# A change to a kernel

A Trainium2 kernel in Tile. Each change is traced through the code before it is run; then its result is given, and at the end why.

## The inputs

From the reference program:

~~~python
D_MODEL = 1024
BATCH = 1
SEQ = 2048
DEPTH = 1
D_MIX = D_MODEL
DN_WIDTH = D_MIX // 2
DN_HEADS = 4
DN_HEAD_DIM = DN_WIDTH // DN_HEADS
CONV_K = 4
DN_CHUNK = 64
SGU_WIDTH = D_MIX - DN_WIDTH
SGU_GROUPS = 4
SGU_GROUP_DIM = SGU_WIDTH // SGU_GROUPS
SGU_CHUNK = 128
IN_COLS = 4 * DN_WIDTH + 2 * DN_HEADS + 2 * SGU_WIDTH
MOE_GROUPS = 8
EXPERTS_PER_GROUP = 8
N_EXPERTS = MOE_GROUPS * EXPERTS_PER_GROUP
TOP_K = 2
D_EXPERT = D_MODEL // 2
MOE_BLOCK = 128
DEEPNORM_ALPHA = (2.0 * DEPTH) ** 0.25
DEEPNORM_BETA = (8.0 * DEPTH) ** -0.25
LN_EPS = 1e-5
RMS_EPS = 1e-6
kernel_name = "hybrid_deltanet_sgu_hmoe_deepnorm"
_first_inputs = setup_inputs
_narrow_inputs = setup_inputs
~~~

The reference program's inputs, by name, type and shape:

~~~text
x: float32 [1, 2048, 1024]
w_in: float32 [1, 1024, 3080]
conv_w: float32 [1, 4, 1536]
a_log: float32 [1, 4]
dt_bias: float32 [1, 4]
dn_norm_w: float32 [1, 128]
sgu_ln_g: float32 [1, 512]
sgu_ln_b: float32 [1, 512]
w_spatial: float32 [1, 4, 128, 128]
b_spatial: float32 [1, 4, 128]
w_out: float32 [1, 1024, 1024]
ln1_g: float32 [1, 1024]
ln1_b: float32 [1, 1024]
w_router_group: float32 [1, 1024, 8]
b_router_group: float32 [1, 8]
w_router_expert: float32 [1, 1024, 64]
b_router_expert: float32 [1, 64]
w_gate: float32 [1, 64, 1024, 512]
w_up: float32 [1, 64, 1024, 512]
w_down: float32 [1, 64, 512, 1024]
ln2_g: float32 [1, 1024]
ln2_b: float32 [1, 1024]
~~~

## The kernel

This version passes the check below. Parts that the changes do not touch are left out, as marked.

~~~python
from contextlib import ExitStack
import numpy as np
import concourse.bass as bass
import concourse.tile as tile
from concourse import mybir
from concourse.masks import make_identity
F32 = mybir.dt.float32
FR = mybir.dt.float32r
BF = mybir.dt.bfloat16
I32 = mybir.dt.int32
U32 = mybir.dt.uint32
AF = mybir.ActivationFunctionType
OP = mybir.AluOpType
AX = mybir.AxisListType
PSUM = bass.MemoryType.PSUM
P = 128
D = 1024
S = 2048
NT = S // P
CH = 512
NCH = S // CH
TPC = CH // P
H = 4
KD = D // P
NE = 64
DE = 512
# ... lines 27 to 29 left out
NF, NPER, PLACES = 4, 5, "ppppBbppmmmmm"
PER = len(PLACES)
PAIR, MID = PLACES.count("p"), PLACES.count("m")
LAST = NPER * (1 + MID)
UNITS = NF + NPER * PER
RING = 12, 14
# ... lines 36 to 47 left out
def bc(ap, shape):
    return ap.to_broadcast(shape)
# ... lines 50 to 52 left out
class Threads:
# ... lines 54 to 56 left out
    def add(self, gen, prio, delay=0):
        s = [prio, self.t + delay, gen, True]
        self.side.append(s)
# ... lines 60 to 92 left out
class K:
    def __init__(self, tc, ins, out, scr):
        self.tc, self.nc, self.i, self.out, self.scr = tc, tc.nc, ins, out, scr
    def split(self, hi, lo, src, engine=None):
        nc = self.nc
        nc.scalar.activation(hi, src, AF.Copy)
# ... lines 99 to 104 left out
    def consts(self, pool):
        nc = self.nc
        self.ident = pool.tile([P, P], F32, name="ident")
        make_identity(nc, self.ident)
        self.half = pool.tile([P, 16], F32, name="half")
        nc.vector.memset(self.half, -0.5)
    def rpow(self, out, in_, w):
        self.nc.gpsimd.tensor_tensor(out, in_, self.half[:, :w], OP.pow)
    def mixer(self, base, keep, moe_load):
        tc, nc, I = self.tc, self.nc, self.i
        ident = self.ident
        hb = [P, H, P]
        CB = 16
        NB = P // CB
        W = TPC * H
        sh = [P, TPC, H]
# ... lines 121 to 123 left out
        def pool(ctx, name, bufs, side, space=None):
            kw = {"space": space} if space is not None else {}
            return ctx.enter_context(tc.tile_pool(name=name, bufs=bufs, side=side, reuse_waits="tile", **kw))
        fp = pool(right, "m_f", 4, "right")
        tp = pool(right, "m_t", 2, "right")
        sp = pool(right, "m_s", 2, "right")
        psall = ExitStack()
        psb = pool(psall, "m_pb", 4, "left", PSUM)
        psd = pool(psall, "m_pd", 4, "left", PSUM)
        cp = pool(left, "m_c", 1, "left")
        xp = pool(left, "m_x", 4, "left")
        wp = pool(left, "m_w", 2, "left")
        bp = pool(left, "m_b", 2, "left")
# ... lines 137 to 140 left out
        def mask(m):
            return bc(m.unsqueeze(1), hb)
        def rows(v):
            return bc(v.unsqueeze(2), hb)
        class Feed:
# ... lines 146 to 150 left out
            def load(f):
                while f.next_load < len(f.src) and f.next_load < f.next_split + f.depth:
# ... lines 153 to 156 left out
                    f.raw.append(rv)
                    f.next_load += 1
            def split(f):
                ap, n, width, dst = f.src[f.next_split]
                if dst is None:
                    hi = f.wp.tile([P, f.width], FR, tag="hi", bufs=f.parts, name="whi")[:, :n * width].rearrange("p (k n) -> p k n", k=n)
                    lo = f.wp.tile([P, f.width], FR, tag="lo", bufs=f.parts, name="wlo")[:, :n * width].rearrange("p (k n) -> p k n", k=n)
                else:
                    hi, lo = dst()
                f.load()
                self.split(hi, lo, f.raw.pop(0))
                f.out.append((hi, lo))
                f.next_split += 1
                f.load()
            def get(f):
                f.next_get += 1
                while f.next_split < min(f.limit, f.next_get + f.ahead):
                    f.split()
                return f.out.pop(0)
        GV = [(0, 4), (4, 4)]
        ORDER = list(range(16, 20)) + list(range(16))
        PART = [5, 15]
        for j in range(2):
            ORDER.insert(ORDER.index(PART[j]), 20 + j)
        def xtile():
            return (xp.tile([P, 2, CH], FR, tag="xh", name="xh"), xp.tile([P, 2, CH], FR, tag="xl", name="xl"))
        def pieces(c):
            xq = [(I["xT"][c, :, 2 * q:2 * q + 2, :], 2, CH, xtile) for q in range(4)]
            wv = [(I["w_v"][0, :, k:k + n, :], n, 260, None) for k, n in GV]
            pcs = [xq[0], wv[0], xq[1], xq[2], wv[1], xq[3]]
            pcs += [(I["w_v"][1, :, k:k + n, :], n, 260, None) for k, n in GV]
            for m in ORDER:
                pcs.append((I["w_out"][:, 2 * c + m - 20:2 * c + m - 19, :], 1, D, None) if m >= 20 else (I["w_q"][m], KD, P, None))
            return pcs
        def part_out(o, j):
            hi, lo = o.feed.get()
            nc.sync.dma_start(self.scr["w"][0][:, 2 * o.c + j, :], hi[:, 0, :].bitcast(F32))
            nc.sync.dma_start(self.scr["w"][1][:, 2 * o.c + j, :], lo[:, 0, :].bitcast(F32))
        feed = Feed(wp, [p for c in range(NCH) for p in pieces(c)], 3)
        feed.load()
        feed.split()
        feed.split()
        ones = cp.tile([P, P], F32, name="ones")
        nc.vector.memset(ones, 1.0)
        tri = cp.tile([P, P], F32, name="tri")
        nc.gpsimd.affine_select(tri, ones, pattern=[[1, P]], compare_op=OP.is_ge, fill=0.0,
                                base=0, channel_multiplier=-1)
        gts = cp.tile([P, P], F32, name="gts")
        nc.gpsimd.affine_select(gts, ones, pattern=[[-1, P]], compare_op=OP.is_gt, fill=0.0,
                                base=0, channel_multiplier=1)
        convw = cp.tile([P, 12, 4], F32, name="convw")
        nc.sync.dma_start(convw, I["conv_w"])
        alog = cp.tile([P, H], F32, name="alog")
        nc.sync.dma_start(alog, I["a_log"].partition_broadcast(P))
        dtb = cp.tile([P, H], F32, name="dtb")
        nc.sync.dma_start(dtb, I["dt_b"].partition_broadcast(P))
        sgg = cp.tile([P, H], F32, name="sgg")
        nc.sync.dma_start(sgg, I["sgu_g"])
        sgb = cp.tile([P, H], F32, name="sgb")
        nc.sync.dma_start(sgb, I["sgu_b"])
        dnw = cp.tile([P, 1], F32, name="dnw")
        nc.sync.dma_start(dnw, I["dn_w"])
        wsT = cp.tile(hb, F32, name="wsT")
        nc.sync.dma_start(wsT, I["w_sp"])
        cst = cp.tile(hb, F32, name="cst")
        nc.sync.dma_start(cst.rearrange("p g t -> p (g t)"), I["b_sp"].partition_broadcast(P))
        fill = bp.tile([P, CH + 3], I32, tag="pj", name="fill")[:, :CH]
        blk = {P: ones}
# ... lines 225 to 230 stand in the diff
        def setup():
            nc.gpsimd.affine_select(wsT, wsT, pattern=[[0, H], [1, P]], compare_op=OP.is_ge, fill=0.0,
                                    base=0, channel_multiplier=-1)
            nc.gpsimd.memset(fill, SENT)
            nc.vector.memset(carry, 0.0)
            nc.vector.memset(St[0], 0.0)
            nc.vector.memset(hpos, 0.5)
            for b in (16, 32, 64):
                t = cp.tile([P, P], F32, name=f"blk{b}")
                tv = t.rearrange("p (a c) -> p a c", c=b)
                nc.gpsimd.affine_select(tv, ones.rearrange("p (a c) -> p a c", c=b),
                                        pattern=[[-b, P // b], [0, b]], compare_op=OP.is_ge,
                                        fill=0.0, base=0, channel_multiplier=1)
# ... lines 244 to 249 stand in the diff
                nc.vector.tensor_tensor(t, t, gts, OP.mult)
                bm[b] = t
                for z in range(2):
                    hf[b, z] = cp.tile([P, 1], F32, name=f"hf{b}_{z}")
                nc.vector.tensor_reduce(hf[b, 1], t, AX.X, OP.max)
                nc.vector.tensor_scalar(hf[b, 0], hf[b, 1], -1.0, 1.0, op0=OP.mult, op1=OP.add)
            nc.gpsimd.affine_select(id16, bc(ones[:, 0:1].unsqueeze(2), [P, CB, CB]), pattern=[[1, CB], [-1, CB]],
                                    compare_op=OP.is_equal, fill=0.0, base=0, channel_multiplier=0)
            nc.scalar.activation(alog, alog, AF.Exp)
        def setup_cst():
            pr = psd.tile([P, 512], F32, tag="dn", name="prs")
            nc.tensor.matmul(pr, ones, wsT.rearrange("p g t -> p (g t)"), start=True, stop=True)
            for g in range(H):
                nc.vector.scalar_tensor_tensor(cst[:, g, :], pr[:, g * P:(g + 1) * P], sgb[:, g:g + 1], cst[:, g, :],
                                               OP.mult, OP.add)
        prefills = []
        tv = self.scr["tab"].rearrange("(p r) c -> p (r c)", p=P)
        for z in range(2):
            prefills.append((tv[:, z * 2048:(z + 1) * 2048], bc(fill.unsqueeze(1), [P, 4, 512])))
        def four(lhsT, rhs, name):
            p = psd.tile(hb, F32, tag="dn", name=name)
            for h in range(H):
                nc.tensor.matmul(p[:, h, :], lhsT(h), rhs(h), start=True, stop=True)
            return p
        def tfour(src, name):
            p = psd.tile(hb, F32, tag="dn", name=name)
            for h in range(H):
                nc.tensor.transpose(p[:, h, :], src(h), ident)
            return p
        def sumsq(pt, out4):
            sq = tp.tile(hb, F32, tag="ta", bufs=5, name="sq")
            nc.scalar.activation(sq, pt, AF.Square)
            nc.vector.tensor_reduce(out4, sq, AX.X, OP.add)
        class O:
            pass
        def xsl(t, k, s):
            return t[k // 2][:, k % 2, s]
        def xpiece(o, q):
            while len(o.xh) <= q:
                h, l = o.feed.get()
                o.xh.append(h), o.xl.append(l)
        def tokmajor(o, width, fin):
            ps = [psb.tile([P, 512], F32, tag="big", name="pz") for _ in range(TPC)]
            for k in range(KD):
                xpiece(o, k // 2)
                if k % 4 == 0:
                    hi, lo = o.feed.get()
                for t in range(TPC):
                    ts = slice(t * P, (t + 1) * P)
                    self.mm3(ps[t][:, :width], xsl(o.xh, k, ts), xsl(o.xl, k, ts), hi[:, k % 4, :], lo[:, k % 4, :],
                             k == 0, k == KD - 1)
                    yield 3 * width * 0.42
            for t in range(TPC):
                fin(t, ps[t])
        def chmajor(o, m, fin, last=False):
            if m in PART:
                part_out(o, PART.index(m))
            hi, lo = o.feed.get()
            if o.late is not None:
                o.late()
                o.late = None
            ps = psb.tile([P, 512], F32, tag="big", name="pm")
            for k in range(KD):
                self.mm3(ps, hi[:, k, :], lo[:, k, :], xsl(o.xh, k, slice(0, CH)), xsl(o.xl, k, slice(0, CH)),
# ... lines 314 to 318 left out
        def conv(o, m, out):
            def fin(ps):
                pj = bp.tile([P, CH + 3], F32, tag="pj", name="pj")
                nc.gpsimd.tensor_copy(pj[:, :3], carry[:, m, :])
                nc.scalar.activation(pj[:, 3:], ps, AF.Copy)
                nc.scalar.activation(out, ps, AF.Copy, scale=convw[:, m, 3:4])
# ... lines 325 to 335 left out
        def main_a(o, prev, side, done):
            if prev is not None:
                done(prev.vp)
            o.ba = sp.tile([P, TPC, 8], F32, tag="ba", name="ba", bufs=1)
            o.vg = [bp.tile([P, 512], F32, tag="kv", name="vg", bufs=5) for _ in range(TPC)]
# ... lines 341 to 354 left out
            o.uT = bp.tile([P, H, CH], F32, tag="G", name="uT", bufs=1)
# ... lines 356 to 360 left out
        def main_b(o, prev, side, done):
# ... lines 362 to 364 left out
            for h in range(H):
# ... lines 366 to 368 left out
                ks.append(bp.tile([P, CH], F32, tag="kv", name="kT", bufs=5))
# ... lines 370 to 373 left out
            for h in range(H):
# ... lines 375 to 377 left out
                v = bp.tile([P, CH], F32, tag="kv", name="vT", bufs=5)
                vs.append(v)
# ... lines 380 to 382 left out
            o.qT = [fp.tile([P, CH], F32, tag="qT", name="qT") for _ in range(H)]
# ... lines 384 to 389 left out
            o.zT = fp.tile([P, H, CH], F32, tag="zT", name="zT", bufs=1)
# ... lines 391 to 398 left out
        def gate_norm(o):
            o.mv, o.rs = [], []
            for t in range(TPC):
                mv = sp.tile([P, H, 2], F32, tag="mv", bufs=4, name="mv")
                for g in range(H):
                    st = sp.tile([P, 6], F32, tag="st", name="st")
                    nc.vector.bn_stats(st, o.vg[t][:, g * P:(g + 1) * P])
                    nc.vector.bn_aggr(mv[:, g, :], st)
                rs = sp.tile([P, H], F32, tag="rs", bufs=4, name="rs")
                nc.vector.tensor_scalar(rs, mv[:, :, 1], LN_EPS, None, op0=OP.add)
                self.rpow(rs, rs, H)
                o.mv.append(mv), o.rs.append(rs)
                yield 0, 500
            for t in range(TPC):
                for g in range(H):
                    gs = slice(g * P, (g + 1) * P)
# ... lines 415 to 417 left out
        def gating(o):
            for t in range(TPC):
                pm = four(lambda g: o.vg[t][:, g * P:(g + 1) * P], lambda g: wsT[:, g, :], "pmx")
                yt = tp.tile(hb, F32, tag="ta", bufs=5, name="yts")
# ... lines 422 to 425 left out
                nc.sync.dma_start(self.scr["yT"][o.c, :, 4:8, t * P:(t + 1) * P], yt)
        def gates(o):
            ba = o.ba
            g3 = sp.tile(sh, F32, tag="g3", name="g3", bufs=1)
            ab = sp.tile(sh, F32, tag="gab", name="gab", bufs=1)
            mx = sp.tile(sh, F32, tag="gmx", name="gmx", bufs=1)
            be = sp.tile(sh, F32, tag="be", name="be", bufs=1)
            bsq = o.bsq = sp.tile(sh, F32, tag="bsq", name="bsq", bufs=1)
            nc.vector.tensor_tensor(g3, ba[:, :, 4:8], bc(dtb.unsqueeze(1), sh), OP.add)
# ... lines 435 to 440 left out
            nc.vector.scalar_tensor_tensor(g3, ab, -1.0, bc(alog.unsqueeze(1), sh), OP.mult, OP.mult)
# ... lines 442 to 446 left out
            pg = psd.tile([P, 512], F32, tag="dn", name="pg")
            nc.tensor.matmul(pg[:, 0:16], tri, gf, start=True, stop=True)
            nc.tensor.matmul(pg[:, 16:32], gts, gf, start=True, stop=True)
            nc.tensor.matmul(pg[:, 32:48], ones, gf, start=True, stop=True)
            o.eg = sp.tile([P, 3, TPC, H], F32, tag="eg", name="eg")
# ... lines 452 to 454 left out
            for t in range(TPC):
                gm = tp.tile(hb, F32, tag="ta", bufs=5, name="gm")
                nc.vector.tensor_tensor(gm, mask(tri), rows(g3[:, t, :]), OP.mult)
                gms.append(gm)
            yield 500, 6500
            for t in range(TPC):
                yield from scanned(o, t)
                pd = psd.tile([P, 512], F32, tag="dn", name="pd")
                nc.tensor.matmul(pd, gts, gms[t].rearrange("p h i -> p (h i)"), start=True, stop=True)
                d = fp.tile(hb, F32, tag="dec", name="dec")
                nc.scalar.activation(d.rearrange("p h i -> p (h i)"), pd, AF.Exp)
                nc.gpsimd.affine_select(d, d, pattern=[[0, H], [1, P]], compare_op=OP.is_ge, fill=0.0,
                                        base=0, channel_multiplier=-1)
                o.dec.append(d)
                yield 860, 0
        def blocks(d):
            return d.rearrange("w b r s -> (b r) w s")
        def scanned(o, t):
            while o.prev is not None and o.prev.tiles <= t:
                yield 0, 500
        def after(s):
            while s[3]:
                yield 0, 500
        def ktrans(o, ks):
            o.kt = [fp.tile(hb, F32, tag="kt", name="kt") for _ in range(TPC)]
            rk = o.rk = sp.tile(sh, F32, tag="rk", name="rk", bufs=1)
            for t in range(TPC):
                yield from scanned(o, t)
                pt = tfour(lambda h: ks[h][:, t * P:(t + 1) * P], "ptk")
                nc.scalar.activation(o.kt[t], pt, AF.Copy)
                sumsq(pt, rk[:, t, :])
                yield 440, 5000
        def kprep(o):
            o.ktT = []
            G = o.G = bp.tile([P, TPC, H, P], F32, tag="G", name="G", bufs=1)
            Gc = sp.tile([P, W, CB], F32, tag="Gc", name="Gc", bufs=1)
            rk = o.rk
            rkf = rk.rearrange("p t h -> p (t h)")
            nc.vector.tensor_scalar(rkf, rkf, RMS_EPS, None, op0=OP.add)
            self.rpow(rkf, rkf, W)
            yield 0, 4000
            nc.vector.tensor_tensor(rkf, rkf, o.bsq.rearrange("p t h -> p (t h)"), OP.mult)
            for t in range(TPC):
                nc.vector.tensor_tensor(o.kt[t], o.kt[t], rows(rk[:, t, :]), OP.mult)
                if t % 2:
                    yield 0, 1500
            for t in range(TPC):
                p2 = tfour(lambda h: o.kt[t][:, h, :], "p2")
                kT = fp.tile(hb, F32, tag="ktT", name="ktT")
                nc.scalar.activation(kT, p2, AF.Copy)
                o.ktT.append(kT)
                yield 440, 500 if t < 3 else 0
            for t in range(TPC):
                kT = o.ktT[t]
                pk = four(lambda h: kT[:, h, :], lambda h: kT[:, h, :], "pk")
                nc.scalar.activation(G[:, t], pk, AF.Copy)
                gd = tp.tile(hb, F32, tag="ta", bufs=5, name="gd")
                nc.gpsimd.tensor_tensor(gd, G[:, t], mask(blk[CB]), OP.mult)
                nc.vector.tensor_reduce(Gc[:, t * H:(t + 1) * H, :], gd.rearrange("p h (b s) -> p h s b", s=CB), AX.X, OP.add)
                yield 870, 500 if t < 3 else 3000
            nc.sync.dma_start(blocks(self.scr["blk"][0]), Gc)
            yield 0, 3500
            L = sp.tile([P, CB, CB], F32, tag="L", name="L", bufs=1)
            nc.sync.dma_start(L, self.scr["blk"][0].rearrange("w b r s -> (w b) r s"))
            o.L = L
        def merge(o):
            yield 0, 5000
            Tt = sp.tile([P, CB, CB], F32, tag="Tt", name="Tt", bufs=1)
            nc.vector.tensor_copy(Tt, id16)
            pr = sp.tile([P, CB, CB], F32, tag="pr", name="pr", bufs=1)
            for i in range(1, CB):
                nc.vector.tensor_tensor(pr[:, :i, :i], Tt[:, :i, :i], bc(o.L[:, i:i + 1, :i], [P, i, i]), OP.mult)
                nc.vector.tensor_reduce(Tt[:, :i, i], pr[:, :i, :i], AX.X, OP.add, negate=True)
                yield 0, 1000
            Ti = sp.tile([P, CB, CB], F32, tag="L", name="Ti", bufs=1)
            nc.vector.tensor_copy(Ti, Tt.rearrange("p c i -> p i c"))
            XYc = []
            yield 0, 1000
# ... lines 533 to 568 stand in the diff
                    else:
                        N = o.T[t]
                    nc.vector.tensor_scalar(N[:, :, :b], X, hf[b, 0], None, op0=OP.mult)
                    nc.vector.scalar_tensor_tensor(N[:, :, b:], X, hf[b, 1], p2, OP.mult, OP.subtract)
                    X = N
# ... lines 574 to 585 stand in the diff
            for i in range(9 + TPC):
                for t in range(TPC):
                    if 0 <= i - t < 9:
                        pe = next(st[t])
                        yield pe, (0, 500, 0, 0)[t]
        def vprep(o, vs):
            o.vb = []
            for t in range(TPC):
                pt = tfour(lambda h: vs[h][:, t * P:(t + 1) * P], "ptv")
                v = fp.tile(hb, F32, tag="vb", name="vb")
                nc.vector.tensor_tensor(v, pt, rows(o.bsq[:, t, :]), OP.mult)
                o.vb.append(v)
                yield 440, 500
        def qprep(o):
            o.rq = rq = sp.tile([P, TPC, H], F32, tag="rq", name="rq")
            for t in range(TPC):
                pt = tfour(lambda h: o.qT[h][:, t * P:(t + 1) * P], "ptq")
                sumsq(pt, rq[:, t, :])
                yield 440, 500
            rqf = rq.rearrange("p t h -> p (t h)")
            nc.vector.tensor_scalar(rqf, rqf, RMS_EPS, float(P), op0=OP.add, op1=OP.mult)
            self.rpow(rqf, rqf, W)
            o.rq2 = sp.tile([P, TPC, H], F32, tag="rq2", name="rq2")
            nc.vector.tensor_tensor(o.rq2, rq, rq, OP.mult)
        def attn(o):
            o.at = []
            for t in range(TPC):
                tsl = slice(t * P, (t + 1) * P)
                pa = four(lambda h: o.ktT[t][:, h, :], lambda h: o.qT[h][:, tsl], "pa")
                nc.vector.tensor_tensor(o.dec[t], pa, o.dec[t], OP.mult)
                o.at.append(o.dec[t])
                yield 870, 0
        def scan(o):
            o.outs = []
            def out(t, y, ro):
                nc.vector.tensor_tensor(ro, ro, o.rq[:, t, :], OP.mult)
                nc.vector.tensor_tensor(y, y, rows(ro), OP.mult)
                yield 0, 8000
                py = tfour(lambda h: y[:, h, :], "pyt")
                yt = tp.tile(hb, F32, tag="ta", bufs=5, name="ytd")
                nc.vector.tensor_tensor(yt, py, o.zT[:, :, t * P:(t + 1) * P], OP.mult)
                yield 440, 5000
                nc.sync.dma_start(self.scr["yT"][o.c, :, 0:4, t * P:(t + 1) * P], yt)
            for t in range(TPC):
                tsl = slice(t * P, (t + 1) * P)
                S0, S1 = St[t % 2], St[(t + 1) % 2]
                pp = four(lambda h: o.ktT[t][:, h, :], lambda h: S0[:, h, :], "pp")
                R = tp.tile(hb, F32, tag="R", bufs=1, name="R")
                nc.vector.tensor_tensor(R, pp, rows(o.eg[:, 0, t, :]), OP.mult)
                nc.vector.tensor_tensor(R, o.vb[t], R, OP.subtract)
                po = four(lambda h: o.qT[h][:, tsl], lambda h: S0[:, h, :], "po")
                nc.gpsimd.tensor_tensor(o.kt[t], o.kt[t], rows(o.eg[:, 1, t, :]), OP.mult)
                yield 1740, 1500
                y = tp.tile(hb, F32, tag="o", name="o")
                nc.vector.tensor_tensor(y, po, rows(o.eg[:, 0, t, :]), OP.mult)
                pv = four(lambda h: o.T[t][:, h, :], lambda h: R[:, h, :], "pv")
                V = tp.tile(hb, F32, tag="V", bufs=1, name="V")
                nc.scalar.activation(V, pv, AF.Copy)
                yield 870, 3500
                pS = four(lambda h: o.kt[t][:, h, :], lambda h: V[:, h, :], "pS")
                for h in range(H):
                    nc.vector.scalar_tensor_tensor(S1[:, h, :], S0[:, h, :], o.eg[:, 2, t, h:h + 1], pS[:, h, :],
                                                   OP.mult, OP.add)
# ... lines 649 to 651 left out
                ro = sp.tile([P, H], F32, tag="ro", name="ro")
# ... lines 653 to 656 left out
                o.outs.append(run.add(out(t, y, ro), 1, 5500))
# ... lines 658 to 673 left out
        cp2 = pool(base, "o_c", 1, "left")
        yp = pool(base, "o_y", 4, "left")
        wp2 = pool(base, "o_w", 2, "left")
        bp2 = pool(base, "o_b", 2, "left")
        sp2 = pool(base, "o_s", 1, "left")
# ... lines 679 to 689 left out
        nc.gpsimd.iota(io64, pattern=[[1, NE]], base=0, channel_multiplier=0, allow_small_or_imprecise_dtypes=True)
        rec = cp2.tile([P, NT, 2, 4], I32, name="rec")
        nc.gpsimd.iota(rec[:, :, :, 0], pattern=[[P, NT], [0, 2]], base=0, channel_multiplier=1)
        nc.gpsimd.iota(rec[:, :, :, 2], pattern=[[2 * P, NT], [1, 2]], base=0, channel_multiplier=2)
# ... lines 694 to 698 left out
        nc.gpsimd.affine_select(lts, onesb, pattern=[[1, P]], compare_op=OP.is_gt, fill=0.0,
                                base=0, channel_multiplier=-1)
# ... lines 701 to 710 left out
        for c, t0, nt in units:
            kp = 1024 // (nt * P)
            pcs += [(self.scr["yT"][c, :, k:k + kp, t0 * P:(t0 + nt) * P], kp, nt * P, ytile(kp, nt * P)) for k in range(0, KD, kp)]
        feed = Feed(wp2, pcs, 0, ahead=0, width=1024)
        wq, kept = [], {}
        def wload():
# ... lines 717 to 720 left out
            for j in range(2):
                nc.sync.dma_start(q[j].bitcast(F32), self.scr["w"][j][:, k:k + 2, z * 512:(z + 1) * 512])
            if u == KEPT:
                kept[z, k] = q
            wq.append(q)
# ... lines 726 to 733 left out
        loads = [lambda i=i, k=k: keep["ring"][i].append(self.load1(i, k)) for i, k in list(in_use(NF))[:NR]]
        def main_c(o, side):
# ... lines 736 to 739 left out
            def residual(t):
                rows_of.append((o, t))
# ... lines 742 to 745 left out
                o.xr.append(bp2.tile([P, D], F32, tag="xr", bufs=NXR, name="xr"))
                nc.sync.dma_start(o.xr[t], I["x"][tt * P:(tt + 1) * P, :])
            for z in range(2):
                ps = [psb.tile([P, 512], F32, tag="big", name="po2") for _ in range(nt)]
                for k in range(KD):
                    if z == 0 and k % kp == 0:
                        yy.append(feed.get())
# ... lines 753 to 769 left out
                zz = slice(z * 512, (z + 1) * 512)
# ... lines 771 to 773 left out
            bc = side(logits(o), 2, 13000)
            o.rt = side(chain(after(bc), *([after(o.before.rt)] if o.before is not None else []), route(o)), 3)
        def norm(o):
# ... lines 777 to 784 left out
            if o.last:
                for t, xr in enumerate(o.xr):
# ... lines 787 to 802 left out
        def logits(o):
            c, t0, nt = o.unit
            t0 += c * TPC
            o.pl = psd.tile([P, TPC, 72], F32, tag="dn", name="pl")
            for t, xr in enumerate(o.xr):
# ... lines 808 to 810 left out
                for z in range(2):
                    pt = tfour(lambda k: xr[:, (4 * z + k) * P:(4 * z + k + 1) * P], "pt")
                    nc.scalar.activation(hT[:, 4 * z:4 * z + 4, :], pt, AF.Copy)
                yield 880, 2500
                (nc.scalar if o.last else nc.sync).dma_start(self.scr["h"][(t0 + t) * P:(t0 + t + 1) * P, :], xr)
# ... lines 816 to 819 left out
        def route(o):
            c, t0, nt = o.unit
            lg = sp2.tile([P, TPC, 72], F32, tag="lg", name="lg")[:, :nt]
            nc.vector.tensor_tensor(lg, o.pl[:, :nt], bc(br.unsqueeze(1), [P, nt, 72]), OP.add)
            yield from self.route(c * TPC + t0, lg, sp2, psd, io64, rec, onesb, lts, eacc, scat)
        prev.sc = run.add(chain(attn(prev), scan(prev)), 0)
        before = None
# ... lines 827 to 831 left out
        for u, unit in enumerate(units):
# ... lines 833 to 850 left out
        self.plan(keep, cp2, psd, plan, onesb, eacc)
        psall.close()
    def plan_consts(self, keep, cp):
# ... lines 854 to 856 left out
        def iota(name, shape, pattern, base, mult, sl=None, dt=F32):
            if name not in c:
                c[name] = cp.tile(shape, dt, name="p" + name)
            nc.gpsimd.iota(c[name] if sl is None else c[name][:, :, sl], pattern=pattern, base=base,
                           channel_multiplier=mult, allow_small_or_imprecise_dtypes=True)
        for a, b in places():
            kind, nth = PLACES[a], PLACES[:a].count(PLACES[a])
            if kind in "pm":
                n, first = (PAIR, LAST) if kind == "p" else (MID, NPER)
                iota("rank", per, [[n, NPER], [1, b - a]], first + nth, 0, slice(a, b))
            else:
                iota("rank", per, [[1, NPER], [0, 1]], 0, 0, slice(a, b))
        iota("base", per, [[0, NPER], [0, PER]], 0, NE)
        z = PLACES.index("b")
        iota("base", per, [[0, NPER], [0, 1]], P * NE, NE, slice(z, z + 1))
        nc.gpsimd.iota(keep["rows"][:, :NF], pattern=[[1, NF]], base=0, channel_multiplier=NE)
# ... lines 873 to 878 left out
    def plan(self, keep, cp, psd, c, onesb, eacc):
        nc = self.nc
        LB = UNITS - NF
        pc = psd.tile([P, NE], F32, tag="dn", name="pc")
        nc.tensor.matmul(pc, onesb, eacc, start=True, stop=True)
        pcc = psd.tile([NE, 1], F32, tag="dn", name="pcc")
# ... lines 885 to 890 left out
        prc = psd.tile([NE, 1], F32, tag="dn", name="prc")
        nc.tensor.matmul(prc, more, onesb[:NE, 0:1], start=True, stop=True)
        prr = psd.tile([P, NE], F32, tag="dn", name="prr")
# ... lines 894 to 898 left out
        pp = psd.tile([P, LB], F32, tag="dn", name="pperm")
# ... lines 900 to 902 left out
        nc.vector.tensor_tensor(rows, pp.rearrange("p (a b) -> p a b", b=PER), c["base"], OP.add)
# ... lines 904 to 909 left out
        nc.vector.tensor_scalar(t, prr, float(NPER), float(P), op0=OP.is_lt, op1=OP.mult)
        nc.vector.tensor_scalar(cap, prr, float(LAST), -float(h), op0=OP.is_ge, op1=OP.mult)
        nc.vector.tensor_tensor(cap, cap, t, OP.add)
        nc.vector.memset(cap[:, :NF], 0.0)
        nc.vector.tensor_scalar(cap, cap, float(P), None, op0=OP.add)
# ... lines 915 to 919 left out
        nc.vector.tensor_reduce(n, ov, AX.X, OP.add)
        nc.vector.tensor_copy(keep["n"], n)
    def route(self, t0, lg, sp, psd, io64, rec, onesb, lts, eacc, scat):
        tc, nc = self.tc, self.nc
        T = lg.shape[1]
        def s3(n, tag, dt=F32):
            return sp.tile([P, TPC, n], dt, tag=tag, name=tag)[:, :T]
        gm, gi = s3(8, "gm"), s3(8, "gi", U32)
        for t in range(T):
# ... lines 929 to 934 left out
        nc.vector.tensor_tensor(oh, bc(io64[:, 0:8].unsqueeze(1), [P, T, 8]), bc(gf, [P, T, 8]), OP.is_equal)
        ex = s3(8, "ex")
        nc.vector.tensor_tensor(ex, lg[:, :, 0:8], bc(gm[:, :, 0:1], [P, T, 8]), OP.subtract)
# ... lines 938 to 940 left out
        for t in range(T):
            nc.vector.tensor_tensor(wm[:, t, :].rearrange("p (g e) -> p g e", g=8),
                                    lg[:, t, 8:72].rearrange("p (g e) -> p g e", g=8),
                                    bc(oh[:, t, :].unsqueeze(2), [P, 8, 8]), OP.mult)
        yield 0, 0
        wi = s3(8, "wi")
        nc.vector.tensor_reduce(wi, wm.rearrange("p t (g e) -> p t e g", g=8), AX.X, OP.add)
        em, ei = s3(8, "em"), s3(8, "ei", U32)
        for t in range(T):
# ... lines 950 to 954 left out
        nc.vector.scalar_tensor_tensor(ee, bc(gf, [P, T, 2]), 8.0, ee, OP.mult, OP.add)
# ... lines 956 to 959 left out
        E = sp.tile([P, TPC, 2, NE], F32, tag="E", name="E")[:, :T]
        EB = s3(64, "EB", BF)
        for t in range(T):
            nc.vector.tensor_tensor(E[:, t], bc(io64.unsqueeze(1), [P, 2, NE]), bc(ee[:, t, :].unsqueeze(2), [P, 2, NE]), OP.is_equal)
        nc.vector.tensor_tensor(EB, E[:, :, 0, :], E[:, :, 1, :], OP.add)
        yield 0, 5500
        pp = psd.tile([P, T, NE], F32, tag="dn", name="pp2")
        for t in range(T):
# ... lines 968 to 972 left out
        nc.vector.tensor_reduce(pg, ex, AX.X, OP.add)
# ... lines 974 to 976 left out
        w2 = rec[:, t0:t0 + T, :, 1].bitcast(F32)
# ... lines 978 to 984 left out
        for t in range(T):
            nc.vector.tensor_tensor(E[:, t], E[:, t], bc(pp[:, t, :].unsqueeze(1), [P, 2, NE]), OP.mult)
        nc.vector.tensor_reduce(po, E, AX.X, OP.add)
        yield 0, 3000
        row = sp.tile([P, TPC, 2], I32, tag="row", bufs=6, name="row")[:, :T]
        rowv = s3(2, "rowv", I32)
        nc.vector.scalar_tensor_tensor(rowv, po, float(NE), ee, OP.mult, OP.add)
        for t in range(T):
            nc.vector.tensor_tensor(eacc, eacc, EB[:, t, :], OP.add)
        yield 0, 3000
        for t in range(T):
            for j in range(2):
                nc.gpsimd.tensor_copy(row[:, t, j:j + 1], rowv[:, t, j:j + 1])
                ins = nc.gpsimd.indirect_dma_start(
                    out=self.scr["tab"], out_offset=bass.IndirectOffsetOnAxis(ap=row[:, t, j:j + 1].bitcast(U32), axis=0),
                    in_=rec[:, t0 + t, j, :], in_offset=None)
                ins = getattr(ins, "ins", ins)
                for other in scat:
                    tc.declare_no_dep(ins, other, reason="a row of the table belongs to one expert and one position")
                scat.append(ins)
    def phase3(self, ctx, keep, gb):
# ... lines 1006 to 1010 left out
        cp = ctx.enter_context(tc.tile_pool(name="p3c", bufs=1))
        wp = ctx.enter_context(tc.tile_pool(name="p3w", bufs=LEAD + 1))
        tp = ctx.enter_context(tc.tile_pool(name="p3t", bufs=2))
# ... lines 1014 to 1016 left out
        ident = self.ident
# ... lines 1018 to 1025 left out
        def table(i, rows):
            nc.gpsimd.indirect_dma_start(out=tix[:, i, :], out_offset=None, in_=self.scr["tab"], in_offset=ioff(rows),
                                         bounds_check=S * NE - 1, oob_is_err=False)
        def further():
# ... lines 1030 to 1041 left out
            nc.gpsimd.iota(li, pattern=[[1, NL + 1]], base=0, channel_multiplier=0, allow_small_or_imprecise_dtypes=True)
            io = cp.tile([P, NE], F32, name="io")
            nc.gpsimd.iota(io, pattern=[[1, NE]], base=0, channel_multiplier=0, allow_small_or_imprecise_dtypes=True)
            for z in range(0, NL + 1, 8):
                n = min(8, NL + 1 - z)
                zz = slice(z, z + n)
                t = tp.tile([P, 512], F32, tag="lt", name="lt", bufs=1).rearrange("p (l e) -> p l e", e=NE)[:, :n]
                full = [P, n, NE]
                nc.vector.tensor_tensor(t, bc(src.unsqueeze(1), full), bc(li[:, zz].unsqueeze(2), full), OP.is_le)
                nc.vector.tensor_reduce(el[:, zz], t, AX.X, OP.add)
                nc.vector.tensor_tensor(t, t, bc(ov.unsqueeze(1), full), OP.mult)
                nc.vector.tensor_reduce(bl[:, zz], t, AX.X, OP.add)
                nc.vector.tensor_tensor(t, bc(io.unsqueeze(1), full), bc(el[:, zz].unsqueeze(2), full), OP.is_equal)
                nc.vector.tensor_tensor(t, t, bc(keep["cap"].unsqueeze(1), full), OP.mult)
                nc.vector.tensor_reduce(bb[:, zz], t, AX.X, OP.add)
# ... lines 1057 to 1059 left out
            nc.gpsimd.iota(pt64, pattern=[[0, 1]], base=0, channel_multiplier=NE, allow_small_or_imprecise_dtypes=True)
            nc.vector.scalar_tensor_tensor(bl, bl, float(NE), bc(pt64, [P, NL + 1]), OP.mult, OP.add)
            wrow = cp.tile([P, 12], F32, name="wrow")
            nc.gpsimd.iota(wrow, pattern=[[1, 12]], base=0, channel_multiplier=12, allow_small_or_imprecise_dtypes=True)
            nc.vector.tensor_tensor(bl, bl, el, OP.add)
            nc.vector.tensor_scalar(li, el, float(NE), float(S * NE), op0=OP.is_ge, op1=OP.mult)
            nc.vector.tensor_tensor(lists[0][:, :, 12], bl, li, OP.add)
            nc.vector.scalar_tensor_tensor(lists[0][:, :, :12], bc(el.unsqueeze(2), [P, NL + 1, 12]), float(P * 12),
                                           bc(wrow.unsqueeze(1), [P, NL + 1, 12]), OP.mult, OP.add)
# ... lines 1069 to 1086 left out
        def run(lo, hi, ring):
            blocks, todo = [], []
            for i in range(lo, hi):
# ... lines 1090 to 1094 left out
                g.two = j == "p"
                g.units = [i, i + 1] if g.two else [i]
                g.again = j == "b"
                g.keeps = j == "B"
                g.idx = tix[:, i, :]
                g.ws = blocks[-1].ws if g.again else [list(ring.get(u, ())) for u in g.units]
                g.x = XG[len(blocks) % NX]
                g.n = len(blocks)
                blocks.append(g)
            queue = []
            for n, k in in_use(len(blocks)):
                g = blocks[n]
                if not g.two:
                    queue.append((g, k))
                if not g.again and k >= len(g.ws[0]):
                    todo += [(g, s, k) for s in range(len(g.units))]
            def loads():
                while todo and self.room() is not None:
                    g, s, k = todo.pop(0)
                    g.ws[s].append(load1(g.units[s], k))
# ... lines 1115 to 1118 left out
            def ahead(n=LEAD):
                while queue and len(waiting) < n and len(queue[0][0].ws[0]) > queue[0][1]:
# ... lines 1121 to 1123 left out
                    waiting.append((hi_, lo_))
# ... lines 1125 to 1131 left out
            def after(g, n):
                n += g.n
                return blocks[n] if n < len(blocks) else None
# ... lines 1135 to 1138 left out
            def rows(g):
                if g is not None:
                    nc.gpsimd.indirect_dma_start(out=g.x, out_offset=None, in_=self.scr["h"],
                                                 in_offset=ioff(g.idx[:, 0:1]), bounds_check=S - 1, oob_is_err=False)
            def transp(g):
                if g is None:
                    return
                if g.two:
                    g.xT = tp.tile([P, KD, P], F32, tag="xh", name="exT")
                else:
                    g.xh = tp.tile([P, KD, P], FR, tag="xh", name="exh")
                    g.xl = tp.tile([P, KD, P], FR, tag="xl", name="exl")
                for z in range(2):
                    pt = ps_t.tile([P, 4, P], F32, tag="tr", name="ept")
                    for k in range(4):
                        nc.tensor.transpose(pt[:, k, :], g.x[:, (4 * z + k) * P:(4 * z + k + 1) * P], ident)
                    zs = slice(4 * z, 4 * z + 4)
                    if g.two:
                        nc.scalar.activation(g.xT[:, zs, :], pt, AF.Copy)
                    else:
                        self.split(g.xh[:, zs, :], g.xl[:, zs, :], pt)
            def residual(g):
                if g is not None:
                    g.f = tp.tile([P, D], F32, tag="f", name="f", bufs=3)
                    nc.scalar.activation(g.f, g.x, AF.Identity, scale=g.idx[:, 3:4].bitcast(F32))
            H2 = P // 2
            two = [slice(0, H2), slice(H2, P)]
            def gate_up(g, k):
# ... lines 1167 to 1169 left out
                if g.two:
                    for z, ps in enumerate((g.pg, g.pu)):
                        for s, r in enumerate(two):
# ... lines 1173 to 1180 left out
            def hidden(g):
                g.sg = tp.tile([P, DE], F32, tag="sg", name="sg")
                nc.scalar.activation(g.sg, g.pg, AF.Silu)
                nc.vector.tensor_tensor(g.sg, g.sg, g.pu, OP.mult)
            def hidden_t(g):
# ... lines 1186 to 1188 left out
                for k in range(4):
                    nc.tensor.transpose(pt[:, k, :], g.sg[:, k * P:(k + 1) * P], ident)
                if g.two:
                    g.hT = tp.tile([P, 4, P], F32, tag="hT0", name="hTw")
                    nc.scalar.activation(g.hT, pt, AF.Copy)
                else:
                    g.hT = [tp.tile([P, 4, P], FR, tag=f"hT{z}", name=f"hT{z}") for z in range(2)]
                    self.split(*g.hT, pt)
                g.pd = [ps_d.tile([P, 512], F32, tag="dn", name="epd") for _ in range(2)]
            def down(g, k):
                if g is None:
                    return
                halves = [(g.pd[z], slice(z * 512, (z + 1) * 512)) for z in range(2)]
                if g.two:
                    for pd, zz in halves:
                        for s, r in enumerate(two):
# ... lines 1205 to 1214 left out
            def weigh(g):
                if g is None:
                    return
                for z in range(2):
                    zz = slice(z * 512, (z + 1) * 512)
                    nc.vector.scalar_tensor_tensor(g.f[:, zz], g.pd[z], g.idx[:, 1:2].bitcast(F32), g.f[:, zz], OP.mult, OP.add)
                ins = nc.gpsimd.indirect_dma_start(out=self.scr["y"], out_offset=ioff(g.idx[:, 2:3]), in_=g.f,
                                                   in_offset=None, bounds_check=2 * S - 1, oob_is_err=False)
                ins = getattr(ins, "ins", ins)
                for other in scatters:
                    tc.declare_no_dep(ins, other, reason="a row belongs to one slot")
                scatters.append(ins)
            loads()
            for n in range(4):
                slots(after(blocks[0], n))
                if n < 2:
                    rows(after(blocks[0], n))
            transp(blocks[0])
            ahead()
            for n in range(len(blocks) + 2):
                g, before, behind, nxt = (blocks[j] if 0 <= j < len(blocks) else None for j in (n, n - 1, n - 2, n + 1))
# ... lines 1236 to 1259 left out
        reg = nc.alloc_registers("blocks")
# ... lines 1261 to 1276 left out
    def norm2(self, ctx, g2, b2):
        tc, nc, I = self.tc, self.nc, self.i
        yp = ctx.enter_context(tc.tile_pool(name="p4y", bufs=NT))
        sp = ctx.enter_context(tc.tile_pool(name="p4s", bufs=4))
        y = self.scr["y"].rearrange("(t j) d -> t j d", j=2)
# ... lines 1282 to 1288 left out
        def stats(t, f):
# ... lines 1290 to 1292 left out
            st, rs = sp.tile([P, 2, 6], F32, tag="st", name="st4"), sp.tile([P, 2], F32, tag="rs", name="rs4")
            for z in range(2):
                nc.vector.bn_stats(st[:, z, :], o[:, z * 512:(z + 1) * 512])
            mv = sp.tile([P, 2], F32, tag="mv", name="mv4")
# ... lines 1297 to 1313 left out
        with tc.manual_schedule():
            todo = [load(t) for t in range(NT)]
            work = []
            for t in range(NT + 2):
                if t < NT:
                    work.append(stats(t, todo[t]))
# ... lines 1320 to 1325 left out
    def run(self):
        tc = self.tc
        with ExitStack() as ctx:
            cp = ctx.enter_context(tc.tile_pool(name="base", bufs=1, side="left"))
# ... lines 1330 to 1335 left out
            with ExitStack() as base:
                with tc.manual_schedule():
                    self.mixer(base, keep, lambda: self.ring(ring))
# ... lines 1339 to 1345 left out
    def ring(self, ctx):
        n = len(self.rp)
        self.rp.append(ctx.enter_context(self.tc.tile_pool(name=f"p3r{n}", bufs=RING[n], side="right", reuse_waits="tile")))
    def room(self):
        for n, h in enumerate(self.held):
            if len(h) < RING[n] or h[0] in self.freed:
                return n
    def piece(self):
# ... lines 1354 to 1358 left out
        h.append(t.name)
# ... lines 1360 to 1364 left out
def layout(inputs):
# ... lines 1366 to 1369 left out
    o["xT"] = x.T.reshape(KD, P, NCH, CH).transpose(2, 1, 0, 3)
# ... lines 1371 to 1379 left out
    o["sgu_g"], o["sgu_b"] = (a[n][0].reshape(H, P).T for n in ("sgu_ln_g", "sgu_ln_b"))
# ... lines 1381 to 1387 left out
    dn = a["w_down"][0].reshape(NE, DE // P, P, D)
    o["w_e"] = np.concatenate([gu, dn], 1).transpose(0, 2, 1, 3)
# ... lines 1390 to 1392 left out
def kernel(**inputs):
# ... lines 1394 to 1399 left out
    with tile.TileContext(nc) as tc:
        scr = {"yT": tc.dram_tile([NCH, P, KD, CH], F32, name="scr_yT"),
               "h": tc.dram_tile([S, D], F32, name="scr_h"),
               "y": tc.dram_tile([2 * S, D], F32, name="scr_y"),
               "blk": [tc.dram_tile([TPC * H, 8, 16, 16], F32, name=f"scr_blk{z}") for z in range(3)],
               "w": [tc.dram_tile([P, KD, D], F32, name=f"scr_w{z}") for z in range(2)],
               "tab": tc.dram_tile([S * NE, 4], I32, name="scr_tab")}
        K(tc, ins, out, scr).run()
    r = _run(nc, [{"in_" + k: v for k, v in arrays.items()}], core_ids=[0])
    return r.results[0]["out_0"].reshape(1, S, D)
~~~

## The check

Each version is built for the chip and then run in the instruction-level simulator with its race detector on. The run must end, and the outputs must be finite and agree with the reference within bounds. A version can fail by a data race, a semaphore race, a deadlock, NaN or inf, wrong values, a read of memory that it has not written, or a refusal by the build. The simulator fills memory that was never written with NaN and refuses most reads of bytes that still belong to an earlier tile. Tile gives a tile its slot at its first write; tiles of one tag take their slots in the order in which the code first writes them, while other ready work may be reordered; a deadlock over slots is found when the kernel is built. The race detector takes semaphore waits and drains, with what follows from them, as order. Queue order serves between TensorE's matmuls and transposes, except in the row-tile case below; on another engine it does not order a compute instruction's write after an earlier compute instruction's read, whatever the distance. It also counts as data races, when nothing orders them, two engines on one PSUM bank and 32-partition quadrant, reads included; two matmuls from different row tiles of one tiling mode into one bank and quadrant; and two Pool instructions in which different Q7 cores both read or both write the same 16 partitions, the cores being counted from each operand's start partition. A wait on an engine's compute instruction covers its earlier compute instructions. Most reads of SBUF or PSUM bytes last written under another tensor's name are refused, padding included.

## Change 1, to the kernel above

~~~diff
--- before.py
+++ after.py
@@ -225,6 +225,7 @@
         hf = {}
         bm = {}
         id16 = cp.tile([P, CB, CB], F32, name="id16")
+        blkF = cp.tile([P, P], F32, name="blkF")
         hpos = cp.tile([P, 16], F32, name="hpos")
         carry = cp.tile([P, 12, 3], F32, name="carry")
         St = [sp.tile(hb, F32, name=f"S{z}", bufs=1) for z in range(2)]
@@ -244,6 +245,14 @@
                 nc.gpsimd.affine_select(tv, tv, pattern=[[b, P // b], [0, b]], compare_op=OP.is_ge,
                                         fill=0.0, base=b - 1, channel_multiplier=-1)
                 blk[b] = t
+            nc.vector.memset(blkF, 0.0)
+            for z in range(2):
+                r = slice(z * P // 2, (z + 1) * P // 2)
+                tv = blkF[r].rearrange("p (n two s) -> p n two s", two=2, s=CB)[:, :, 0, :]
+                nc.gpsimd.affine_select(tv, bc(ones[r, 0:1].unsqueeze(2), [P // 2, NB // 2, CB]),
+                                        pattern=[[-CB, NB // 2], [0, CB]], compare_op=OP.is_ge, fill=0.0, base=0, channel_multiplier=1)
+                nc.gpsimd.affine_select(tv, tv, pattern=[[CB, NB // 2], [0, CB]], compare_op=OP.is_ge, fill=0.0,
+                                        base=CB - 1, channel_multiplier=-1)
             for b in (16, 32, 64):
                 t = cp.tile([P, P], F32, name=f"bm{b}")
                 nc.vector.tensor_tensor(t, blk[2 * b], blk[b], OP.subtract)
@@ -533,36 +542,45 @@
             for z, src in enumerate((Tt, Ti)):
                 nc.sync.dma_start(self.scr["blk"][1 + z].rearrange("w b r s -> (w b) r s"), src)
             yield 0, 3500
-            for z in range(2):
-                d = sp.tile([P, W, CB], F32, tag=("Gc", "pr")[z], name=f"xy{z}", bufs=1)
-                nc.sync.dma_start(d, blocks(self.scr["blk"][1 + z]))
-                XYc.append(d)
-            yield 0, 4000
+            Xc = sp.tile([P, W, CB], F32, tag="Gc", name="xc", bufs=1)
+            nc.sync.dma_start(Xc, blocks(self.scr["blk"][1]))
+            Yc = sp.tile([P, W // 2, CB], F32, tag="pr", name="yc", bufs=1)
+            v = self.scr["blk"][2].rearrange("(v hp) (e two) r s -> hp two e r v s", hp=2, two=2)
+            for hp in range(2):
+                for e in range(NB // 2):
+                    r = hp * P // 2 + e * CB
+                    nc.sync.dma_start(Yc[r:r + CB], v[hp, 0, e])
+            yield 0, 7500
             o.T = []
-            def expand(m, c, b):
-                nc.vector.tensor_tensor(m.rearrange("p h (n s) -> p h n s", s=b), bc(c.unsqueeze(2), [P, H, P // b, b]),
-                                        bc(blk[b].rearrange("p (n s) -> p n s", s=b).unsqueeze(1), [P, H, P // b, b]), OP.mult)
+            H2, HP = H // 2, P // 2
+            half = [slice(z * HP, (z + 1) * HP) for z in range(2)]
+            def expand(m, c, b, to, n):
+                sh = [P, n, P // b, b]
+                nc.vector.tensor_tensor(m.rearrange("p h (n s) -> p h n s", s=b), bc(c.unsqueeze(2), sh),
+                                        bc(to.rearrange("p (n s) -> p n s", s=b).unsqueeze(1), sh), OP.mult)
+            def first(m, b):
+                return m.rearrange("p h (n two s) -> p h n two s", two=2, s=b)[:, :, :, 0, :]
             def bmask(t, b):
-                B = bp.tile(hb, F32, tag="B", name="B", bufs=3)
-                nc.gpsimd.tensor_tensor(B, o.G[:, t], mask(bm[b]), OP.mult)
+                B = bp.tile([P, H, HP], F32, tag="B", name="B", bufs=3)
+                nc.gpsimd.tensor_tensor(B.rearrange("p h (n s) -> p h n s", s=b), first(o.G[:, t], b),
+                                        bc(first(bm[b].unsqueeze(1), b), [P, H, HP // b, b]), OP.mult)
                 return B
-            def narrow(lhsT, rhs, b, name):
-                p = psd.tile([P, 512], F32, tag="dn", name=name)[:, :H * b].rearrange("p (h s) -> p h s", s=b)
-                for h in range(H):
-                    nc.tensor.matmul(p[:, h, :], lhsT[:, h, :], rhs[:, h, :], start=True, stop=True)
-                return p
             def steps(t):
-                X, Yc = (c[:, t * H:(t + 1) * H, :] for c in XYc)
+                X = Xc[:, t * H:(t + 1) * H, :]
                 B = bmask(t, CB)
-                Y = bp.tile(hb, F32, tag="Y", name="Y", bufs=TPC)
-                expand(Y, Yc, CB)
+                Y = bp.tile([P, H2, P], F32, tag="Y", name="Y", bufs=TPC)
+                expand(Y, Yc[:, t * H2:(t + 1) * H2, :], CB, blkF, H2)
                 yield 0
                 for b in (16, 32, 64):
-                    p1 = narrow(B, X, b, "pq")
-                    Q = bp.tile([P, H, P // 2], F32, tag="Q", name="Q")[:, :, :b]
+                    p1 = psd.tile([P, 512], F32, tag="dn", name="pq")[:, :H2 * b].rearrange("p (h s) -> p h s", s=b)
+                    for h in range(H):
+                        nc.tensor.matmul(p1[half[h % 2], h // 2, :], B[:, h, :], X[:, h, :], start=True, stop=True)
+                    Q = bp.tile([P, H2, P // 2], F32, tag="Q", name="Q")[:, :, :b]
                     nc.scalar.activation(Q, p1, AF.Copy)
                     yield 250
-                    p2 = narrow(Y, Q, b, "pxq")
+                    p2 = psd.tile([P, 512], F32, tag="dn", name="pxq")[:, :H * b].rearrange("p (h s) -> p h s", s=b)
+                    for h in range(H):
+                        nc.tensor.matmul(p2[:, h, :], Y[half[h % 2], h // 2, :], Q[half[h % 2], h // 2, :], start=True, stop=True)
                     if b < 64:
                         B = bmask(t, 2 * b)
                         N = bp.tile([P, H, 2 * b], F32, tag=f"X{2 * b}", name="X", bufs=TPC)
@@ -574,12 +592,15 @@
                     if b == 16:
                         o.T.append(fp.tile(hb, F32, tag="T", name="T"))
                     if b < 64:
-                        expand(o.T[t], X, 2 * b)
+                        expand(o.T[t], X, 2 * b, blk[2 * b], H)
                     else:
                         nc.gpsimd.tensor_tensor(o.T[t], o.T[t], o.dec[t], OP.mult)
                     yield 250
                     if b < 64:
-                        p3 = tfour(lambda h: o.T[t][:, h, :], "py")
+                        p3 = psd.tile([P, 512], F32, tag="dn", name="py")[:, :H2 * P].rearrange("p (h s) -> p h s", s=P)
+                        Tf = first(o.T[t], 2 * b)
+                        for h in range(H):
+                            nc.tensor.matmul(p3[half[h % 2], h // 2, :], Tf[:, h], ident, start=True, stop=True)
                         nc.scalar.activation(Y, p3, AF.Copy)
                         yield 440
             st = [steps(t) for t in range(TPC)]
~~~

### Trace

1. Inventory of the diff, in order.
 - Hunk 1 adds `blkF`, a [128,128] F32 constant in pool `m_c`, 512 bytes per partition.
 - Hunk 2, in `setup`, zeroes `blkF` on VectorE and then runs two Pool `affine_select` calls per half, on partitions 0-63 and 64-127.
 - Hunk 3a replaces the two `xy` loads by `Xc` (tag `Gc`) and by a half-size `Yc` (tag `pr`, [128,8,16]), which eight DMAs of 16 partitions fill.
 - Hunk 3b changes `expand` and adds `first`. It narrows `B` to [128,4,64] and `Y` and `Q` to two head columns, with the head's parity on the partition half.
 - Hunk 3c replaces `narrow` by explicit `p1` and `p2` matmuls on psd tiles (tag `dn`).
 - Hunk 4 passes the mask to `expand` and replaces the `tfour` transpose by matmuls against `ident` into `p3`.

2. Contents of `blkF`. `nc.vector.memset(blkF, 0.0)` covers every byte first, and Tile orders the Pool writes after it. The view `[:, :, 0, :]` of `(n two s)` has n = 4, s = 16, at columns 32n to 32n+15. The first select keeps 1 where p - 16n >= 0, and the second where 16n - p + 15 >= 0. With p counted from the slice start, p = 0 gives n = 0, p = 20 gives n = 1, and p = 63 gives n = 3. Compact row 16n+r therefore selects even block 2n. The contents are those intended, in both halves.

3. Pool cores for that hunk. At z = 1 the operands start at partition 64, so by the check's counting core 0 serves partitions 64-79. The whole-tile select `nc.gpsimd.affine_select(gts, ones, ...)` reads `ones` at 64-79 through core 4. The check names two Pool instructions in which different cores both read the same 16 partitions, and `ones` is such an operand. Does a wait separate them? The memset of `blkF` must precede the z = 1 select, but nothing printed makes that memset follow the earlier Pool reads, and the printed lines do not show how Tile treats a read after a read. This stays an open suspicion of a data race. The writes to `blkF` are on disjoint halves, and each in-place select repeats its predecessor's start partition, so the `blkF` writes do not collide among themselves.

4. `Yc` load. `blk[2]` is [16,8,16,16] and is viewed as `hp two e r v s` with hp = 2, v = 8, e = 4. `v[hp, 0, e]` is [16, 8, 16], matching `Yc[r:r + CB]`. The first trip (0,0) writes partitions 0-15, a middle trip (1,0) writes 64-79, and the last (1,3) writes 112-127. Eight DMAs cover all 128 partitions under the name `yc`. Index v = w//2 with w = 4t+h gives 2t + h//2, which agrees with `Yc[:, t * H2:(t + 1) * H2, :]`. The source slicing is on DRAM, so moving r to the front is legal. Tag `pr` has one slot, last used by the `pr` scratch of the 15-step loop; its readers precede in the code, so the release is reachable. `Xc` takes `Gc` as `xy0` did.

5. `Y` expansion. `expand(Y, Yc[...], CB, blkF, H2)` uses the shape [128,2,8,16]; the output is 2 x 128 columns. Each compact row e*16+r lands at block column 2e, and zero appears elsewhere. All operands are SBUF tiles starting at partition 0.

6. `bmask`. For b = 16, `first(o.G[:, t], 16)` is [128,4,4,16] and the mask is [128,1,4,16] broadcast over heads. For b = 64 they are [128,4,1,64] and [128,1,1,64]. Output `B` has 64 columns per head in every case. These Pool operands begin at partition 0, so their cores match.

7. `p1`. Stationary `B[:, h, :]` has K = 128 and M = 64; moving `X[:, h, :]` has N = b. Outputs are `p1[half[h % 2], h // 2, :]`: h = 0 to partitions 0-63 column slot 0, h = 1 to 64-127 slot 0, h = 2 to 0-63 slot 1, h = 3 to 64-127 slot 1. All four use all rows of the array, so only the column tile differs. Different column tiles address different quadrants. Each is a single `start=True` group, so h = 2 clearing the bits of h = 0 loses no data. Every byte that the Q copy reads is written. This closes.

8. `p2`. The line is `nc.tensor.matmul(p2[:, h, :], Y[half[h % 2], h // 2, :], Q[half[h % 2], h // 2, :], start=True, stop=True)`. K is now 64 and M is 128. For h = 0, operands start at partition 0, so the row tile is 0-63. For h = 1 they start at 64, row tile 64-127. For h = 2 and h = 3 the same pair repeats. The output is partitions 0-127 each time. With b = 16 the columns are 16h to 16h+15, bytes 0-255 of one psd tile; with b = 64 they are bytes 0-1023. The tile is at most 2 KiB, so all four heads share one bank and all four quadrants.

9. Does anything order h = 0 against h = 1? Both are TensorE instructions issued back to back, with no consumer between them. The cross-engine waits, such as the one for `Q` from ScalarE, precede both. The Trainium skill's PSUM page states that different row tiles cannot access one bank at the same time, that software must synchronise them, and that two such writes raise the collision error. Queue order therefore does not serve here, and the check names this case outright. Disjoint columns do not help, since the unit is bank and quadrant. The removed `narrow` used full-height `lhsT[:, h, :]`, with K = 128, so one row tile. The failure is present at t = 0, b = 16, and at every later trip.

10. `p3`. `Tf[:, h]` is [128, n, 2b], with 64 elements in total, so M = 64 and K = 128; `ident` gives N = 128. Outputs go to halves by parity, as in step 7, on full rows. The result is the transpose of the even blocks in compact order, matching the layout of `Y` needed by the next level. Values close.

11. Forecast. Arithmetic, coverage and shapes hold in the printed lines, so neither wrong values nor an unwritten read is expected. The Pool reads of step 3 are a possible race. The `p2` pair is a certain one on every schedule: row tiles 0 and 64 write one PSUM bank and quadrant without a wait. The race detector should report a data race.

Verdict before the run: it fails with a data race (chance of passing: 4 in 100).

### Result

The version was refused by the build.

~~~text
AssertionError: matmul: the stationary operand (lhsT) lowers to [[512, 128], [64, 2], [1, 32]], which must be a [K, M] pattern with exactly one free dimension (got 3 dims including the partition dim); slice or rearrange lhsT so its free dims merge (the compiler back end: "RHS AP can only have one free dimension")
  line 63, in step: r = next(s[2], None)
  line 52, in chain: yield from g
  line 610, in merge: pe = next(st[t])
  line 603, in steps: nc.tensor.matmul(p3[half[h % 2], h // 2, :], Tf[:, h], ident, start=True, stop=True)
~~~

## Trying a fix

The message refuses the stationary `Tf[:, h]` of `p3`: [[512, 128], [64, 2], [1, 32]]. At `b` = 16, `first(o.T[t], 32)` takes two even blocks of 32 columns, 64 apart, so 64 output rows come from two runs that cannot merge; at `b` = 32 one run of 64 remains. The change set this off by replacing `tfour`. A repair must give each matmul one run. A copy would need another tile; one matmul per block writes the right column quadrants directly, all with K = 128. Two suspicions of the trace are mended too. Step 9: even and odd heads of `p2` get separate banks. Step 3: Pool reads `ones` at partitions 64-127 through other cores; adding the halves of `blk[CB]` on VectorE gives `blkF` without Pool.

~~~diff
--- before.py
+++ after.py
@@ -247,11 +247,7 @@
                 blk[b] = t
             nc.vector.memset(blkF, 0.0)
-            for z in range(2):
-                r = slice(z * P // 2, (z + 1) * P // 2)
-                tv = blkF[r].rearrange("p (n two s) -> p n two s", two=2, s=CB)[:, :, 0, :]
-                nc.gpsimd.affine_select(tv, bc(ones[r, 0:1].unsqueeze(2), [P // 2, NB // 2, CB]),
-                                        pattern=[[-CB, NB // 2], [0, CB]], compare_op=OP.is_ge, fill=0.0, base=0, channel_multiplier=1)
-                nc.gpsimd.affine_select(tv, tv, pattern=[[CB, NB // 2], [0, CB]], compare_op=OP.is_ge, fill=0.0,
-                                        base=CB - 1, channel_multiplier=-1)
+            nc.vector.tensor_tensor(blkF.rearrange("p (n two s) -> p n two s", two=2, s=CB)[:, :, 0, :],
+                                    blk[CB][:, :P // 2].rearrange("p (n s) -> p n s", s=CB),
+                                    blk[CB][:, P // 2:].rearrange("p (n s) -> p n s", s=CB), OP.add)
             for b in (16, 32, 64):
                 t = cp.tile([P, P], F32, name=f"bm{b}")
@@ -561,4 +557,6 @@
             def first(m, b):
                 return m.rearrange("p h (n two s) -> p h n two s", two=2, s=b)[:, :, :, 0, :]
+            def pair(m, z):
+                return m.rearrange("p (v two) s -> p v two s", two=2)[:, :, z, :]
             def bmask(t, b):
                 B = bp.tile([P, H, HP], F32, tag="B", name="B", bufs=3)
@@ -579,7 +577,8 @@
                     nc.scalar.activation(Q, p1, AF.Copy)
                     yield 250
-                    p2 = psd.tile([P, 512], F32, tag="dn", name="pxq")[:, :H * b].rearrange("p (h s) -> p h s", s=b)
+                    p2 = [psd.tile([P, 512], F32, tag="dn", name=f"pxq{z}")[:, :H2 * b].rearrange("p (h s) -> p h s", s=b)
+                          for z in range(2)]
                     for h in range(H):
-                        nc.tensor.matmul(p2[:, h, :], Y[half[h % 2], h // 2, :], Q[half[h % 2], h // 2, :], start=True, stop=True)
+                        nc.tensor.matmul(p2[h % 2][:, h // 2, :], Y[half[h % 2], h // 2, :], Q[half[h % 2], h // 2, :], start=True, stop=True)
                     if b < 64:
                         B = bmask(t, 2 * b)
@@ -588,5 +587,6 @@
                         N = o.T[t]
                     nc.vector.tensor_scalar(N[:, :, :b], X, hf[b, 0], None, op0=OP.mult)
-                    nc.vector.scalar_tensor_tensor(N[:, :, b:], X, hf[b, 1], p2, OP.mult, OP.subtract)
+                    for z in range(2):
+                        nc.vector.scalar_tensor_tensor(pair(N[:, :, b:], z), pair(X, z), hf[b, 1], p2[z], OP.mult, OP.subtract)
                     X = N
                     if b == 16:
@@ -599,7 +599,9 @@
                     if b < 64:
                         p3 = psd.tile([P, 512], F32, tag="dn", name="py")[:, :H2 * P].rearrange("p (h s) -> p h s", s=P)
-                        Tf = first(o.T[t], 2 * b)
                         for h in range(H):
-                            nc.tensor.matmul(p3[half[h % 2], h // 2, :], Tf[:, h], ident, start=True, stop=True)
+                            for n in range(HP // (2 * b)):
+                                r = h % 2 * HP + n * 2 * b
+                                nc.tensor.matmul(p3[r:r + 2 * b, h // 2, :], o.T[t][:, h, 4 * b * n:4 * b * n + 2 * b], ident,
+                                                 start=True, stop=True)
                         nc.scalar.activation(Y, p3, AF.Copy)
                         yield 440
~~~

Each `p3` stationary is now one run of 32 or 64 columns, and its outputs start at partitions 0, 32, 64 or 96. `p2` takes two of the four `dn` slots at once, consumed right after by two VectorE instructions. Heads of one row tile share a bank, which queue order serves. SBUF use does not grow. Left-out lines and tile placement are the remaining risks. Chance of passing: 77 in 100.

The patched version passed the check.

The run confirms that the build takes runs of 32 or 64 columns as stationaries and that the whole patch passes; the patched version was not run on a chip. It cures the fault for the check. It gives up one matmul per head at b = 16, now two, and a shared bank for `p2`, now two `dn` slots and two VectorE instructions. The `p2` and `blkF` hunks were not tested alone. Packing the even blocks in a tile was another way.

## Why change 1 failed

The rule that decides the case is the compiler back end's, quoted in the message: a stationary operand is a [K, M] pattern with exactly one free dimension. The assertion fires while the kernel is built, before anything is simulated. In the kernel before the change, `tfour(lambda h: o.T[t][:, h, :], "py")` read a full dense row of 128 columns per head, which is one run.

On a chip. The build refuses this version, so no program exists and nothing reaches a chip.

The trace in hindsight. Step 10 went wrong. It took `Tf[:, h]` as "[128, n, 2b], with 64 elements in total, so M = 64". It counted elements and assumed that a pattern of two separate runs may be a stationary operand. Step 6 had already treated such a view, but as a Pool operand.

Step 11's "Arithmetic, coverage and shapes hold in the printed lines" repeated the error of step 10. Its "The race detector should report a data race", and with it the kind of failure in the verdict, overlooked that a refusal by the build comes before any race report.

The pair in steps 8 and 9 rests on the PSUM page: row tiles 0 and 64 write one bank with no wait. No run showed it, since the refused version was never simulated. The patched version does not have it, since even and odd heads write separate `dn` tiles. Step 3's reads of `ones[r, 0:1]` from partition 64 were not run either; the patched version builds `blkF` on VectorE, so those reads are gone, and its pass does not tell whether the detector would have reported them.

To carry over. When a change hands a strided view to a matmul as `lhsT`, write out its steps and counts for each loop value and check that the free dimensions merge into one. The element count alone does not show this, and one trip may merge where another does not.
